# A change to a kernel

A Trainium2 kernel in Tile. Each change is traced through the code before it is run; then its result is given, and at the end why.

## The inputs

From the reference program:

~~~python
D_MODEL = 1024
BATCH = 1
SEQ = 2048
DEPTH = 1
HEAD_DIM = 64
SWA_Q_HEADS = 8
SWA_KV_HEADS = 2
SWA_GROUP = SWA_Q_HEADS // SWA_KV_HEADS
SWA_WINDOW = 128
SB_HEADS = 8
BLOCK = 128
N_EXPERTS = 32
N_GROUPS = 8
EXPERTS_PER_GROUP = N_EXPERTS // N_GROUPS
TOP_K = 2
D_EXPERT = 512
MOE_BLOCK = 128
LN_EPS = 1e-5
DEEPNORM_ALPHA = (2 * DEPTH) ** 0.25
DEEPNORM_BETA = (8 * DEPTH) ** -0.25
PROJ_SIZES = (SWA_Q_HEADS * HEAD_DIM, SWA_KV_HEADS * HEAD_DIM, SWA_KV_HEADS * HEAD_DIM,
              SB_HEADS * HEAD_DIM, SB_HEADS * HEAD_DIM, SB_HEADS * HEAD_DIM,
              D_MODEL, D_MODEL)
VALUE_SLOTS = (2, 5)
kernel_name = "hybrid_swa_stickbreak_groupmoe_deepnorm"
_drawn_inputs = setup_inputs
def setup_inputs(seed: int = 0) -> dict:
    key = jax.random.key(seed)
    ks = jax.random.split(key, 16)
    n_in = sum(PROJ_SIZES)
    col_scale = jnp.concatenate([
        jnp.full((n,), DEEPNORM_BETA if i in VALUE_SLOTS else 1.0, jnp.float32)
        for i, n in enumerate(PROJ_SIZES)])
    d_a = SWA_Q_HEADS * HEAD_DIM
    d_b = SB_HEADS * HEAD_DIM
    nrm = lambda k, shape: jax.random.normal(k, shape, jnp.float32)
    return {
        "x": nrm(ks[0], (BATCH, SEQ, D_MODEL)),
        "w_in": nrm(ks[1], (DEPTH, D_MODEL, n_in)) * (D_MODEL ** -0.5) * col_scale,
        "b_in": 0.02 * nrm(ks[2], (DEPTH, n_in)),
        "attn_sinks": nrm(ks[3], (DEPTH, SWA_Q_HEADS)),
        "w_branch_a": nrm(ks[4], (DEPTH, d_a, D_MODEL)) * (d_a ** -0.5) * DEEPNORM_BETA,
        "w_branch_b": nrm(ks[5], (DEPTH, d_b, D_MODEL)) * (d_b ** -0.5) * DEEPNORM_BETA,
        "w_out": nrm(ks[6], (DEPTH, D_MODEL, D_MODEL)) * (D_MODEL ** -0.5) * DEEPNORM_BETA,
        "ln1_g": 1.0 + 0.02 * nrm(ks[7], (DEPTH, D_MODEL)),
        "ln1_b": 0.02 * nrm(ks[8], (DEPTH, D_MODEL)),
        "w_router": nrm(ks[9], (D_MODEL, N_EXPERTS)) * (D_MODEL ** -0.5),
        "router_bias": 0.01 * nrm(ks[10], (N_EXPERTS,)),
        "w_gate": nrm(ks[11], (DEPTH, N_EXPERTS, D_MODEL, D_EXPERT)) * (D_MODEL ** -0.5),
        "w_up": nrm(ks[12], (DEPTH, N_EXPERTS, D_MODEL, D_EXPERT)) * (D_MODEL ** -0.5) * DEEPNORM_BETA,
        "w_down": nrm(ks[13], (DEPTH, N_EXPERTS, D_EXPERT, D_MODEL)) * (D_EXPERT ** -0.5) * DEEPNORM_BETA,
        "ln2_g": 1.0 + 0.02 * nrm(ks[14], (DEPTH, D_MODEL)),
        "ln2_b": 0.02 * nrm(ks[15], (DEPTH, D_MODEL)),
    }
def setup_inputs(seed=0):
    import zlib
    import numpy as np
    out = dict(_drawn_inputs(seed))
    spreads = {}
    factors = {'b_in': 4.62, 'attn_sinks': 5.38, 'ln2_g': 2.873, 'ln2_b': 2.865}
    for name, (base, spread) in spreads.items():
        noise = np.random.default_rng([zlib.crc32(name.encode()), seed]).standard_normal(out[name].shape)
        drawn = base * np.exp(spread * noise) if base else spread * noise
        out[name] = __import__('jax').numpy.asarray(drawn.astype(out[name].dtype))
    for name, factor in factors.items():
        out[name] = (out[name] * factor).astype(out[name].dtype)
    return out
~~~

## The kernel

This version passes the check below. Parts that the changes do not touch are left out, as marked.

~~~python
import bisect
from contextlib import ExitStack
import numpy as np
import concourse.bass as bass
from concourse.bass import ds
import concourse.tile as tile
from concourse import mybir
from concourse._compat import with_exitstack
F32 = mybir.dt.float32
F32R = mybir.dt.float32r
BF16 = mybir.dt.bfloat16
I32 = mybir.dt.int32
AF = mybir.ActivationFunctionType
OP = mybir.AluOpType
AX = mybir.AxisListType
PSUM = bass.MemoryType.PSUM
T = 2048
D = 1024
KD = 8
HD = 64
HALF = 1024
BLK = 128
NEG = -1.0e30
ROWS = T + 128
CAPB = 192
GRP = (0, 6, 1, 5, 2, 3, 4, 7)
WIDE = (4, 3, 2, 2, 2, 1, 0, 0)
MIX = {4: (0, 1, 2, 3), 3: (0, 3, 1, 2), 2: (0, 2, 1, 3), 1: (1, 0, 2, 3), 0: (0, 1, 2, 3)}
SLOT = [4 * p + r for p in GRP for r in MIX[WIDE[p]]]
BIG = [r < WIDE[p] for p in GRP for r in MIX[WIDE[p]]]
DONE = (1, 3, 5, 7, 9, 11, 14, 16)
NOV = 32
TROW = 33 * ROWS // 128
SYNC = mybir.DependencyInfo(mybir.DependencyClass.Sync, mybir.DependencyReason.DATA)
NOSYNC = mybir.DependencyInfo(mybir.DependencyClass.NoSync, mybir.DependencyReason.DATA)
NPACE = 32 * 48
LEAD = 12.5
LEAD_END = -4.0
ALPHA = 2.0 ** 0.25
EPS = 1e-5
class Layer:
    def __init__(self, ctx, tc, io, scr):
        self.ctx, self.tc, self.nc = ctx, tc, tc.nc
        self.io, self.scr = io, scr
        self.sb = ctx.enter_context(tc.tile_pool(name="sb", bufs=1))
        self.ps = ctx.enter_context(tc.tile_pool(name="ps", bufs=1, space=PSUM))
        self.n = 0
        self.work, self.mark_w, self.mark_i = 0.0, [], []
    BUFS = {"X": 8, "V": 5, "A": 2, "R": 2, "F": 5, "G": 4, "H": 6, "Y": 2, "C": 2, "Z": 3, "B": 4}
    WORDS = {"X": 2048, "V": 2048, "A": 2048, "R": 2056, "F": 1024, "G": 512, "H": 512, "Y": 1024, "C": 256,
             "Z": 1024, "B": 128}
    def t(self, tag, shape, dt=F32, name=None):
        self.n += 1
        w = int(np.prod(shape[1:]))
        assert w <= self.WORDS[tag], (tag, shape)
        return self.sb.tile(shape, dt, name=f"{name or tag}_{self.n}", tag=tag, bufs=self.BUFS[tag])
    def p(self, tag, shape, dt=F32):
        self.n += 1
        return self.ps.tile(shape, dt, name=f"p{tag}_{self.n}", tag=tag, bufs=2)
    def c(self, name, shape, dt=F32, tag=None):
        return self.sb.tile(shape, dt, name=name, tag=tag or name, bufs=1)
    def split(self, src, hi, lo, lo_eng=None):
        nc = self.nc
        nc.scalar.activation(hi, src, AF.Copy)
        (lo_eng or nc.vector).tensor_tensor(lo, src, hi, op=OP.subtract)
    def consts(self):
        nc, io = self.nc, self.io
        ji = self.ji = self.c("ji", [128, 128], I32)
        nc.gpsimd.iota(ji, pattern=[[1, 128]], base=0, channel_multiplier=-1)
        self.ident = self.c("ident", [128, 128])
        nc.vector.tensor_scalar(self.ident, ji, 0.0, None, op0=OP.is_equal)
# ... lines 72 to 74 left out
        nc.vector.tensor_scalar(self.negmask, ji, 0.0, NEG, op0=OP.is_ge, op1=OP.mult)
        self.binT = self.c("binT", [128, 29])
        nc.sync.dma_start(self.binT, io["binT"])
        self.sinks = self.c("sinks", [128, 8])
    def late_consts(self):
        nc, io = self.nc, self.io
        self.bv = self.t("R", [128, 640], F32, "bv")
        nc.sync.dma_start(self.bv, io["bv"].to_broadcast([128, 640]))
        nc.sync.dma_start(self.sinks, io["sinks"].to_broadcast([128, 8]))
        self.ab = self.t("R", [128, 8, 256], F32, "ab")
        nc.sync.dma_start(self.ab, io["alibi"])
    def first_loads(self, j):
        nc = self.nc
        src = self.io["xT"].rearrange("(k p) t -> p k t", p=128)
        wh = self.t("F", [128, KD, 128], F32R, "wh")
        wl = self.t("F", [128, KD, 128], F32R, "wl")
        hi = [self.t("X", [128, 4, 512], F32R, "xh") for _ in range(2)]
        lo = [self.t("X", [128, 4, 512], F32R, "xl") for _ in range(2)]
        for k in range(KD):
            if k % 4 == 0:
                st = self.t("Z", [128, 4, 128], F32, "ws")
                nc.sync.dma_start(st, self.io["w_in"][j][:, k:k + 4])
                self.split(st, wh[:, k:k + 4], wl[:, k:k + 4])
            st = self.t("H", [128, 512], F32, "xs")
# ... lines 99 to 102 left out
    def load_x(self, c):
        nc = self.nc
        hi, lo = [], []
        for q in range(2):
            hi.append(self.t("X", [128, 4, 512], F32R, "xh"))
            lo.append(self.t("X", [128, 4, 512], F32R, "xl"))
        src = self.io["xT"].rearrange("(k p) t -> p k t", p=128)
        for k in range(0, KD, 2):
            st = self.t("Z", [128, 2, 512], F32, "xs")
# ... lines 112 to 115 left out
    def load_w(self, j, tag="F"):
        nc = self.nc
        st = self.t("Z", [128, KD, 128], F32, "ws")
        nc.sync.dma_start(st, self.io["w_in"][j])
        if tag == "F":
            wh = self.t("F", [128, KD, 128], F32R, "wh")
            wl = self.t("F", [128, KD, 128], F32R, "wl")
        else:
            w = self.t(tag, [128, 2, KD, 128], F32R, "w")
            wh, wl = w[:, 0], w[:, 1]
        self.split(st, wh, wl)
        return wh, wl
    def proj(self, ps, w, x, pace=None):
        nc = self.nc
        ins = []
# ... lines 131 to 136 left out
        if pace is not None:
            for i, q in enumerate(ins):
# ... lines 139 to 141 left out
                if j >= 0:
                    self.tc.add_manual_dep(q.ins, self.mark_i[j].ins.name, NOSYNC, reason="order")
    def qk_tile(self, j, c, x, w):
        nc = self.nc
        ps = self.p("mm", [128, 512])
        self.proj(ps, w, x)
        hi = self.t("G", [128, 512], F32R, "qkh")
        lo = self.t("G", [128, 512], F32R, "qkl")
        b = self.binT[:, j:j + 1]
        nc.scalar.activation(hi, ps, AF.Identity, bias=b)
        nc.vector.scalar_tensor_tensor(lo, ps, b, hi, op0=OP.add, op1=OP.subtract)
        cs = slice(c * 512, (c + 1) * 512)
        nc.sync.dma_start(self.scr["qkh"][j * 128:(j + 1) * 128, cs], hi.bitcast(F32))
        nc.sync.dma_start(self.scr["qkl"][j * 128:(j + 1) * 128, cs], lo.bitcast(F32))
    def v_weights(self, g):
        nc = self.nc
        wv = self.io["w_v"]
# ... lines 159 to 172 left out
        for tb in range(4):
# ... lines 174 to 189 left out
    def load_k(self, row, k0, k1):
        nc = self.nc
        kt = self.t("V", [128, k1 - k0], F32R, "kt")
        nc.sync.dma_start(kt[0:64, :].bitcast(F32), self.scr["qkh"][row:row + 64, k0:k1])
        nc.sync.dma_start(kt[64:128, :].bitcast(F32), self.scr["qkl"][row:row + 64, k0:k1])
        return kt
    def load_v(self, hd, b0, b1):
        vt = self.t("V", [128, b1 - b0, 128], F32R, "vt")
        self.nc.sync.dma_start(vt.bitcast(F32), self.scr["v"][hd, :, b0:b1, :])
        return vt
    def load_q(self, row, q0, q1):
        nc = self.nc
        qt = self.t("V", [128, 2, q1 - q0], F32R, "qt")
        for s, nm in ((0, "qkh"), (1, "qkl")):
            for r in range(2):
                nc.sync.dma_start(qt[r * 64:(r + 1) * 64, s, :].bitcast(F32), self.scr[nm][row:row + 64, q0:q1])
        return qt
    def score(self, z, qt, q0, kt, k0, n, last=True):
        nc = self.nc
        nc.tensor.matmul(z, qt[:, 0, q0:q0 + 128], kt[:, k0:k0 + n], start=True, stop=False)
        return nc.tensor.matmul(z, qt[:, 1, q0:q0 + 128], kt[:, k0:k0 + n], start=False, stop=last)
    def swa(self, half, g, pr):
        nc = self.nc
        b0 = half * 8
# ... lines 214 to 219 left out
        for i in range(8):
# ... lines 221 to 230 left out
            st = self.sb.tile([128, 6, 2], F32, name=f"st{self.n}", tag="st", bufs=4)
# ... lines 232 to 262 left out
    def combine(self, y, o):
        nc = self.nc
        t = self.t("C", [64, 2, 128], F32, "oc")
        nc.scalar.activation(t, o[64:128], AF.Copy)
        return nc.vector.tensor_tensor(y, o[0:64], t, op=OP.add)
    def sb_head(self, half, h):
        nc = self.nc
        b0 = half * 8
# ... lines 271 to 326 left out
    def gate_tile(self, j, c, x, pace, w):
        nc = self.nc
        ps = self.p("mm", [128, 512])
        self.proj(ps, w, x, pace)
        sg = self.t("G", [128, 512], F32, "sg")
        nc.scalar.activation(sg, ps, AF.Sigmoid, bias=self.binT[:, 13 + j:14 + j])
        nc.sync.dma_start(self.scr["gate"][j * 128:(j + 1) * 128, c * 512:(c + 1) * 512], sg)
    def gates(self, xs, w):
        ws = {(0, 0): w}
        seq = []
        for h in range(2):
            for j in range(0, 16, 2):
                a, b = [(h, j, 0), (h, j, 1)], [(h, j + 1, 0), (h, j + 1, 1)]
                seq += [a[0], b[0], a[1], b[1]] if (h, j) in ((0, 14), (1, 0)) else a + b
        for i, (h, j, ci) in enumerate(seq):
            if (h, j) not in ws:
                ws[h, j] = self.load_w(13 + j)
            self.gate_tile(j, 2 - 2 * h + ci, xs[ci], i * 24, ws[h, j])
            if h == 0 and not any(q[0] == 0 and q[2] == ci for q in seq[i + 1:]):
                xs[ci] = self.load_x(ci)
    def small(self, shape, dt=F32):
        self.n += 1
        return self.sb.tile(shape, dt, name=f"sm_{self.n}", tag="sm" + str(int(np.prod(shape[1:]))),
                            bufs=4 if np.prod(shape[1:]) < 16 else 2 if np.prod(shape[1:]) < 64 else 1)
    def b(self, shape, dt=F32):
        return self.t("B", shape, dt)
    def norm_consts(self, i):
        nc = self.nc
        gb = self.t("V" if i == 1 else "R", [128, 2, D], F32, "gb")
        nc.sync.dma_start(gb[:, 0, :], self.io[f"ln{i}_g"].to_broadcast([128, D]))
        nc.sync.dma_start(gb[:, 1, :], self.io[f"ln{i}_b"].to_broadcast([128, D]))
        return gb
    def rstd(self, var, n=1):
        v = self.nc.vector
        q = (self.small if n < 3 else self.b)([128, 5, n])
        x, hx, w, y = (q[:, i] for i in range(4))
        v.tensor_scalar(x, var, EPS, None, op0=OP.add)
        v.tensor_scalar(y.bitcast(I32), x.bitcast(I32), 1, None, op0=OP.logical_shift_right)
        v.tensor_scalar(hx, var, EPS, 0.5, op0=OP.add, op1=OP.mult)
        v.tensor_scalar(y.bitcast(I32), y.bitcast(I32), -1.0, float(0x5f3759df), op0=OP.mult, op1=OP.add)
        for i in range(3):
            if n == 1:
                v.scalar_tensor_tensor(w, y, hx, y, op0=OP.mult, op1=OP.mult)
            else:
                v.tensor_tensor(w, y, y, op=OP.mult)
                v.tensor_tensor(w, w, hx, op=OP.mult)
            v.scalar_tensor_tensor(y, w, 1.5, y, op0=OP.subtract, op1=OP.mult, reverse0=True)
        return y
    def moments(self, st):
        mv = self.small([128, 2])
        self.nc.vector.bn_aggr(mv, st)
        return mv[:, 0:1], mv[:, 1:2]
    def tail_setup(self):
        nc = self.nc
        io = self.io
# ... lines 382 to 395 left out
        self.io8 = self.c("io8", [128, 8])
        nc.gpsimd.iota(self.io8, pattern=[[1, 8]], base=-8, channel_multiplier=0, allow_small_or_imprecise_dtypes=True)
        self.tri = self.c("tri", [128, 128], BF16, "negmask")
        nc.vector.tensor_scalar(self.tri, self.ji, 0.0, None, op0=OP.is_gt)
        self.ones = self.c("ones", [128, 128], BF16, "identb")
        nc.vector.memset(self.ones, 1.0)
        self.run = self.c("run", [128, 32], BF16)
        nc.vector.memset(self.run, 0.0)
        self.tok = self.c("tok", [128, 16, 2], I32)
        nc.gpsimd.memset(self.tok, 0)
        nc.gpsimd.iota(self.tok[:, :, 0], pattern=[[128, 16]], base=0, channel_multiplier=1)
        self.irow = self.c("irow", [128, 32])
        nc.gpsimd.iota(self.irow, pattern=[[1, 32]], base=1, channel_multiplier=0, allow_small_or_imprecise_dtypes=True)
        self.icol = self.c("icol", [32, 1])
        nc.gpsimd.iota(self.icol, pattern=[[0, 1]], base=0, channel_multiplier=1, allow_small_or_imprecise_dtypes=True)
        self.lt = self.c("lt", [32, 32])
        nc.vector.tensor_scalar(self.lt, self.ji[0:32, 0:32], 0.0, None, op0=OP.is_lt)
        self.gc = self.c("gc", [128, 96])
        nc.sync.dma_start(self.gc, io["groups"].to_broadcast([128, 96]))
        self.ogs = self.c("ogs", [128, 16, 8], BF16)
        self.grk = self.c("grk", [128, 16], F32, "sinks")
        self.scats = []
        pi = self.t("H", [128, 256], I32, "padi")
        nc.gpsimd.iota(pi, pattern=[[1, 256]], base=0, channel_multiplier=TROW)
        nc.vector.tensor_scalar(pi, pi, 127, None, op0=OP.bitwise_and)
        pad = self.t("H", [128, 256, 2], I32, "pad")
        nc.vector.memset(pad, 0)
        nc.vector.tensor_scalar(pad[:, :, 0], pi, float(T), None, op0=OP.add)
        tv = self.scr["tab"].rearrange("(p r) v -> p r v", r=TROW)
        for i in range(0, TROW, 256):
            n = min(256, TROW - i)
            nc.sync.dma_start(tv[:, i:i + n, :], pad[:, :n, :])
        zz = self.t("Z", [128, D], F32, "zero")
        nc.vector.memset(zz, 0.0)
        nc.sync.dma_start(self.scr["x1"][T:T + 128], zz)
        nc.sync.dma_start(self.scr["y"][T:T + 128], zz)
    def out_weights(self):
        nc = self.nc
        self.woh, self.wol = [], []
        src = self.io["w_out"].rearrange("(k p) n -> p k n", p=128)
        for k0 in range(0, KD, 2):
            wh = self.t("X", [128, 2, D], F32R, "woh")
            wl = self.t("X", [128, 2, D], F32R, "wol")
            for k in range(2):
                st = self.t("Z", [128, D], F32, "wos")
                nc.sync.dma_start(st, src[:, k0 + k, :])
                self.split(st, wh[:, k, :], wl[:, k, :])
            self.woh.append(wh)
            self.wol.append(wl)
    def tail_chunk(self, c):
        nc = self.nc
        cs = slice(c * 512, (c + 1) * 512)
        yh, yl = [], []
        for q in range(2):
            hi = self.t("V", [128, 4, 512], F32R, "yh")
            lo = self.t("V", [128, 4, 512], F32R, "yl")
            m = 1 if c else 2
            for k in range(0, 4, m):
                st = self.t("H" if m == 1 else "Z", [128, m, 512], F32, "yst")
                r = (q * 4 + k) * 128
                nc.sync.dma_start(st, self.scr["yT"][r:r + m * 128, cs].rearrange("(k p) t -> p k t", p=128))
                self.split(st, hi[:, k:k + m, :], lo[:, k:k + m, :])
            yh.append(hi)
            yl.append(lo)
        if c == 0:
            self.out_weights()
        mh = [self.t("A", [128, 4, 512], F32R, "mh") for _ in range(2)]
        ml = [self.t("R", [128, 4, 512], F32R, "ml") for _ in range(2)]
        for n in range(8):
# ... lines 465 to 470 left out
            for q in range(2):
                ps = self.p("mm", [128, 512])
                for k in range(4):
                    nc.tensor.matmul(ps, wh[:, q, k, :], yh[q][:, k, :], start=k == 0, stop=False)
                    nc.tensor.matmul(ps, wh[:, q, k, :], yl[q][:, k, :], start=False, stop=False)
                    nc.tensor.matmul(ps, wl[:, q, k, :], yh[q][:, k, :], start=False, stop=k == 3)
                g = self.t("G", [128, 512], F32, "gl")
                r = (q * 8 + n) * 128
                nc.sync.dma_start(g, self.scr["gate"][r:r + 128, cs])
                nc.vector.tensor_tensor(g, ps, g, op=OP.mult)
                ms.append(g)
            nc.gpsimd.tensor_tensor(ms[0], ms[0], ms[1], op=OP.add)
            self.split(ms[0], mh[n // 4][:, n % 4, :], ml[n // 4][:, n % 4, :])
        def rows(g0, g1):
            aff = self.t("C", [128, g1 - g0, 32])
            for tb in range(g0, g1):
                self.tail_rows(c, tb, mh, ml, aff[:, tb - g0, :])
            return g0, g1, aff
        def route(g0, g1, aff):
            nc.scalar.activation(aff, aff, AF.Sigmoid)
            self.route(c * 4 + g0, g1 - g0, aff, c == 3 and g1 == 4)
        if c < 3:
            route(*rows(0, 4))
        else:
            for g in ((0, 1), (1, 3), (3, 4)):
                route(*rows(*g))
    def tail_rows(self, c, tb, mh, ml, aff):
        nc = self.nc
        rows = slice(c * 512 + tb * 128, c * 512 + (tb + 1) * 128)
        z = self.t("Z", [128, D], F32, "z")
        nc.sync.dma_start(z, self.io["x"][rows])
        st = self.small([128, 2, 6])
        ts = slice(tb * 128, (tb + 1) * 128)
        for nh in range(2):
            ns = slice(nh * 512, (nh + 1) * 512)
            ps = self.p("z", [128, 512])
            for k in range(KD):
                h, l = mh[k // 4][:, k % 4, ts], ml[k // 4][:, k % 4, ts]
                wh, wl = self.woh[k // 2][:, k % 2, ns], self.wol[k // 2][:, k % 2, ns]
                nc.tensor.matmul(ps, h, wh, start=k == 0, stop=False)
                nc.tensor.matmul(ps, h, wl, start=False, stop=False)
                nc.tensor.matmul(ps, l, wh, start=False, stop=k == KD - 1)
# ... lines 513 to 532 left out
    def logits(self, z, tag):
# ... lines 534 to 548 left out
        return lg
    def route(self, b0, n, aff, last):
        nc = self.nc
        v = nc.vector
# ... lines 553 to 565 left out
        v.tensor_reduce(cnt, cmp, axis=AX.X, op=OP.add)
# ... lines 567 to 593 left out
        v.tensor_reduce(sm, ex, axis=AX.X, op=OP.add)
# ... lines 595 to 605 left out
        v.scalar_tensor_tensor(dst, i2, float(ROWS), r2, op0=OP.mult, op1=OP.add)
# ... lines 607 to 660 left out
    def token_list(self):
# ... lines 662 to 668 left out
        inc, exc, base = (k[:, 2].rearrange("p (i g) -> p i g", g=8)[:, i] for i in range(3))
# ... lines 670 to 676 left out
        v.tensor_tensor(m, nb[:, None, :].to_broadcast(sh), nb[:, :, None].to_broadcast(sh), op=OP.is_gt)
        v.tensor_reduce(rank, m, axis=AX.X, op=OP.add)
        v.tensor_tensor(o, self.gc[:, 72:80, None].to_broadcast(sh), rank[:, None, :].to_broadcast(sh), op=OP.is_equal)
        v.tensor_tensor(m, o, tok[:, None, :].to_broadcast(sh), op=OP.mult)
        v.tensor_reduce(cnt, m, axis=AX.X, op=OP.add)
        v.tensor_tensor_scan(inc, cnt, cnt, 0.0, op0=OP.add, op1=OP.bypass)
        v.tensor_tensor(exc, inc, cnt, op=OP.subtract)
        v.tensor_tensor(m, o, exc[:, :, None].to_broadcast(sh), op=OP.mult)
        v.tensor_reduce(base, m.rearrange("p q g -> p g q"), axis=AX.X, op=OP.add)
        f = self.b([128, 16, 8])
        v.tensor_tensor(f, self.ogs, base[:, None, :].to_broadcast([128, 16, 8]), op=OP.mult)
        g = self.b([128, 4, 16])
        v.tensor_reduce(g[:, 0], f, axis=AX.X, op=OP.add)
        v.tensor_tensor(g[:, 0], g[:, 0], self.grk, op=OP.add)
        dst = g[:, 1].bitcast(I32)
        v.tensor_scalar(dst, g[:, 0], 0.5, None, op0=OP.mult)
        late = g[:, 2, 0:8]
        self.late = self.c("late", [1, 2])
        v.tensor_tensor(late, inc, self.gc[:, 80:88], op=OP.is_lt)
        v.tensor_reduce(self.late[:, 0:1], late[0:1], axis=AX.X, op=OP.add)
        prev = []
        for t in range(16):
            st = nc.gpsimd.indirect_dma_start(
                out=self.scr["list"], out_offset=bass.IndirectOffsetOnAxis(ap=dst[:, t:t + 1], axis=0),
                in_=self.tok[:, t, :], in_offset=None)
            for p in prev:
                self.tc.declare_no_dep(st.ins, p.ins, reason="rows of another token")
            prev.append(st)
        self.lst = self.c("lst", [128, 16, 2], I32, "binT")
        nc.sync.dma_start(self.lst, self.scr["list"].rearrange("(b p) v -> p b v", p=128))
    def overflow_list(self):
        nc = self.nc
        v = nc.vector
        w = self.b([32, 3, 32])
        n, inc, exc = (w[:, i] for i in range(3))
        x = self.b([32, 4, 32])
        a, m, b, junk = (x[:, i] for i in range(4))
        ni = self.t("C", [32, 32], I32)
        cap = self.gc[0:32, 32:64]
        v.tensor_tensor(a, self.srt[:, 1], cap, op=OP.subtract)
        v.tensor_scalar(a, a, 0.0, 127.0, op0=OP.max, op1=OP.add)
        v.tensor_copy(ni, a)
        v.tensor_scalar(ni, ni, 7, None, op0=OP.logical_shift_right)
        v.tensor_copy(n, ni)
        v.tensor_tensor_scan(inc, n, n, 0.0, op0=OP.add, op1=OP.bypass)
        v.tensor_tensor(exc, inc, n, op=OP.subtract)
        self.ovn = self.c("ovn", [1, 2], I32)
        v.tensor_copy(self.ovn[:, 0:1], inc[0:1, 31:32])
        v.tensor_tensor(self.late[:, 1:2], self.late[:, 0:1], inc[0:1, 31:32], op=OP.add)
        v.tensor_scalar(self.ovn[:, 1:2], self.late[:, 1:2], 1.0, 16.0, op0=OP.min, op1=OP.mult)
        v.tensor_scalar(m, exc, self.icol, None, op0=OP.is_le)
        v.scalar_tensor_tensor(m, inc, self.icol, m, op0=OP.is_gt, op1=OP.mult)
        v.scalar_tensor_tensor(b, exc, -128.0, cap, op0=OP.mult, op1=OP.add)
        r = self.small([32, 6])
        v.scalar_tensor_tensor(junk, m, 1.0, self.srt[:, 0], op0=OP.mult, op1=OP.mult, accum_out=r[:, 0:1])
        v.scalar_tensor_tensor(junk, m, 1.0, b, op0=OP.mult, op1=OP.mult, accum_out=r[:, 1:2])
        v.scalar_tensor_tensor(r[:, 2:3], self.icol, 128.0, r[:, 1:2], op0=OP.mult, op1=OP.add)
        v.tensor_scalar(r[:, 3:4], r[:, 0:1], 1.0, float(ROWS), op0=OP.add, op1=OP.mult)
        v.tensor_tensor(r[:, 4:5], r[:, 2:3], r[:, 3:4], op=OP.add)
        v.tensor_scalar(r[:, 5:6], r[:, 4:5], float(33 * ROWS - 128), None, op0=OP.min)
        po = self.p("o", [1, 2, 32])
        nc.tensor.matmul(po[:, 0], r[:, 0:1], self.ident[0:32, 0:32], start=True, stop=True)
        nc.tensor.matmul(po[:, 1], r[:, 5:6], self.ident[0:32, 0:32], start=True, stop=True)
        self.ove = self.c("ove", [1, 2, NOV], I32)
        v.tensor_copy(self.ove, po)
    def prep(self, e, row, big):
        nc = self.nc
        S = {"e": e, "w": []}
        tb = [self.sb.tile([q, 2], I32, name=f"tb{self.n}_{q}", tag="tb", bufs=8) for q in (128, 64)[:1 + big]]
        self.n += 1
        S["read"] = nc.sync.dma_start(tb[0], self.scr["tab"][ds(row, 128)])
        if big:
            S["read"] = nc.sync.dma_start(tb[1], self.scr["tab"][ds(row + 128, 64)])
        S["tb"] = tb
        xr = []
        for i, q in enumerate((128, 64)[:len(tb)]):
            xg = self.t("Z", [q, D], F32, "xg")
            S["gather"] = nc.gpsimd.indirect_dma_start(
                out=xg, out_offset=None, in_=self.scr["x1"],
                in_offset=bass.IndirectOffsetOnAxis(ap=tb[i][:, 0:1], axis=0))
            xr.append(xg)
        xt = self.t("A", [128, 2, KD, 128], F32R, "xt")
        for q in range(2):
            pt = self.p("aT", [128, 4, 128])
            for k in range(4):
                nc.tensor.transpose(pt[:, k, :], xr[0][:, (q * 4 + k) * 128:(q * 4 + k + 1) * 128], self.ident)
            self.split(pt, xt[:, 0, q * 4:(q + 1) * 4, :], xt[:, 1, q * 4:(q + 1) * 4, :])
        S["xt"] = xt
        if big:
            x3 = self.x3s[:, self.turn % 2]
            self.turn += 1
            pt = self.p("aT", [128, KD, 64])
            for k in range(KD):
                nc.tensor.transpose(pt[:, k, :], xr[1][:, k * 128:(k + 1) * 128], self.ident[0:64, 0:64])
            self.split(pt, x3[:, :, 0, :], x3[:, :, 1, :])
            S["x3"] = x3
        return S
    def weights(self, name, e, i, lo_eng=None, after=None, sync=True):
        nc = self.nc
        st = self.t("V", [128, 2048], F32, "ws")
        d = nc.sync.dma_start(st, self.io[name][ds(e, 1), :, i * 2048:(i + 1) * 2048].rearrange("o p n -> p (o n)"))
        if after is not None:
            self.tc.add_manual_dep(d.ins, after.ins.name, SYNC if sync else NOSYNC, reason="order")
        wh = self.t("X", [128, 2, 2, 512], F32R, "wh")
        wl = self.t("X", [128, 2, 2, 512], F32R, "wl")
        self.split(st, wh.rearrange("p a b n -> p (a b n)"), wl.rearrange("p a b n -> p (a b n)"), lo_eng)
        return wh, wl
    def gate_up(self, S):
        nc = self.nc
        big = "x3" in S
        ps = [self.p("mm", [128, 512]) for _ in range(2)]
        p3 = [self.p("z", [128, 512]) for _ in range(2)] if big else None
        for c in range(4):
            wh, wl = S["w"][c] if c < len(S["w"]) else self.weights("w_gu", S["e"], c)
            for kk in range(2):
                k = 2 * c + kk
                a, z = k == 0, k == KD - 1
                xh, xl = S["xt"][:, 0, k, :], S["xt"][:, 1, k, :]
                for u in range(2):
                    nc.tensor.matmul(ps[u], xh, wh[:, kk, u, :], start=a, stop=False)
                for u in range(2):
                    nc.tensor.matmul(ps[u], xl, wh[:, kk, u, :], start=False, stop=False)
                if big:
                    x3 = S["x3"][:, k].rearrange("p a b -> p (a b)")
                    for u in range(2):
                        nc.tensor.matmul(p3[u], x3, wh[:, kk, u, :], start=a, stop=False)
                    for u in range(2):
                        nc.tensor.matmul(p3[u], x3, wl[:, kk, u, :], start=False, stop=z)
                for u in range(2):
                    nc.tensor.matmul(ps[u], xh, wl[:, kk, u, :], start=False, stop=z)
        S["ps"], S["p3"] = ps, p3
    def hidden(self, S):
        nc = self.nc
        h = self.t("H", [128, 512], F32, "h")
        nc.scalar.activation(h, S["ps"][0], AF.Silu)
        nc.vector.tensor_tensor(h, h, S["ps"][1], op=OP.mult)
        if S["p3"]:
            gu = []
            for u in range(2):
                t = self.t("H", [64, 512], F32, "gu")
                nc.scalar.activation(t, S["p3"][u][64:128], AF.Copy)
                nc.vector.tensor_tensor(t, S["p3"][u][0:64], t, op=OP.add)
                gu.append(t)
            nc.scalar.activation(gu[0], gu[0], AF.Silu)
            nc.vector.scalar_tensor_tensor(gu[0], gu[0], S["tb"][1][:, 1:2].bitcast(F32), gu[1], op0=OP.mult, op1=OP.mult)
        ht = self.t("F", [128, 2, 4, 128], F32R, "ht")
        pt = self.p("aT", [128, 4, 128])
        for k in range(4):
            nc.tensor.transpose(pt[:, k, :], h[:, k * 128:(k + 1) * 128], self.ident)
        self.split(pt, ht[:, 0], ht[:, 1])
        S["ht"] = ht
        if S["p3"]:
            h3 = self.t("G", [128, 4, 2, 64], F32R, "h3")
            pt = self.p("aT", [128, 4, 64])
            for k in range(4):
                nc.tensor.transpose(pt[:, k, :], gu[0][:, k * 128:(k + 1) * 128], self.ident[0:64, 0:64])
            self.split(pt, h3[:, :, 0, :], h3[:, :, 1, :])
            S["h3"] = h3
    def down(self, S):
        nc = self.nc
        big = "h3" in S
        ws = [self.weights("w_dn", S["e"], c) for c in range(2)]
        g = S["tb"][0][:, 1:2].bitcast(F32)
        y = self.t("F", [128, D], F32, "y")
        y3 = self.t("Y", [64, D], F32, "y3") if big else None
        for nh in range(2):
            ns = slice(nh * 512, (nh + 1) * 512)
            po = self.p("o", [128, 512])
            for f in range(4):
                wh, wl = (w[:, f % 2, nh, :] for w in ws[f // 2])
                nc.tensor.matmul(po, S["ht"][:, 0, f, :], wh, start=f == 0, stop=False)
                nc.tensor.matmul(po, S["ht"][:, 1, f, :], wh, start=False, stop=False)
                nc.tensor.matmul(po, S["ht"][:, 0, f, :], wl, start=False, stop=f == 3)
            nc.scalar.activation(y[:, ns], po, AF.Copy, scale=g)
            if big:
                p3 = self.p("o", [128, 512])
                for f in range(4):
                    wh, wl = (w[:, f % 2, nh, :] for w in ws[f // 2])
                    h3 = S["h3"][:, f].rearrange("p a b -> p (a b)")
                    nc.tensor.matmul(p3, h3, wh, start=f == 0, stop=False)
                    nc.tensor.matmul(p3, h3, wl, start=False, stop=f == 3)
                nc.scalar.activation(y3[:, ns], p3[64:128], AF.Copy)
                nc.vector.tensor_tensor(y3[:, ns], p3[0:64], y3[:, ns], op=OP.add)
        for t, yy in zip(S["tb"], (y, y3)):
            nc.gpsimd.indirect_dma_start(out=self.scr["y"], out_offset=bass.IndirectOffsetOnAxis(ap=t[:, 0:1], axis=0),
                                         in_=yy, in_offset=None, compute_op=OP.add)
    def fence(self, i):
        m = self.nc.gpsimd.memset(self.small([128, 1]), 0.0)
        self.tc.add_manual_dep(m.ins, i.ins.name, NOSYNC, reason="order")
        return m
    def experts(self):
        nc = self.nc
        def expert(i):
            return nc.sync.value_load(self.eid[0:1, i:i + 1], min_val=0, max_val=31)
        def start(i, e=None):
            e = expert(i) if e is None else e
            return self.prep(e, e * ROWS + ROWS, BIG[i])
        self.gb = self.norm_consts(2)
        self.x3s, self.turn = self.t("R", [128, 2, KD, 2, 64], F32R, "x3"), 0
        e = expert(0)
        w = [self.weights("w_gu", e, 0, after=self.fence(self.scats[-1]))]
        cur, nxt, old = start(0, e), start(1), None
        w.append(self.weights("w_gu", e, 1, after=nxt["read"], sync=False))
        w.append(self.weights("w_gu", e, 2, after=self.fence(nxt["gather"])))
        cur["w"] = w
        when = {}
        for q, (b0, b1) in enumerate(zip((0,) + DONE, DONE)):
            for b in range(b0, b1):
                when.setdefault(4 * q + 5 + 2 * (b - b0) if q < 6 else 4 * q + 5 + b - b0, []).append(b)
        for i in range(32):
            if i:
                nxt = start(i + 1) if i < 31 else None
            rows = [self.norm_load(b) for b in when.get(i, ())]
            self.gate_up(cur)
            self.hidden(cur)
            for r in rows:
                self.norm_rows(r, "D")
            if old is not None:
                self.down(old)
            old, cur = cur, nxt
            if i == 1:
                self.token_list()
            if i == 8:
                self.overflow_list()
        self.down(old)
        rows = [self.norm_load(b) for b in (14, 15)]
        for r, how in zip(rows, "DA"):
            self.norm_rows(r, how)
    def norm_load(self, b):
        z = self.t("Y", [128, D], F32, "fz")
        at = bass.IndirectOffsetOnAxis(ap=self.lst[:, b, 0:1], axis=0)
        self.nc.gpsimd.indirect_dma_start(out=z, out_offset=None, in_=self.scr["y"], in_offset=at)
        return z, at
    def norm_rows(self, r, how):
        z, at = r
        self.norm(z, how)
        self.nc.gpsimd.indirect_dma_start(out=self.io["out"], out_offset=at, in_=z, in_offset=None)
    def norm(self, x, how):
        nc = self.nc
        g, b = self.gb[:, 0, :], self.gb[:, 1, :]
        if how == "D":
            st = self.small([128, 2, 6])
            for h in range(2):
                nc.vector.bn_stats(st[:, h, :], x[:, h * 512:(h + 1) * 512])
            mean, var = self.moments(st)
            rs = self.rstd(var)
            nc.vector.scalar_tensor_tensor(x, x, mean, g, op0=OP.subtract, op1=OP.mult)
            nc.vector.scalar_tensor_tensor(x, x, rs, b, op0=OP.mult, op1=OP.add)
            return
        y = self.t("F", [128, D], F32, "fy")
        sm = self.small([128, 5])
        nc.scalar.activation(y, x, AF.Copy, accum_out=sm[:, 0:1])
        nc.vector.tensor_scalar(sm[:, 1:2], sm[:, 0:1], -1.0 / D, None, op0=OP.mult)
        nc.scalar.activation(y, x, AF.Square, bias=sm[:, 1:2], accum_out=sm[:, 2:3])
        nc.vector.tensor_scalar(sm[:, 3:4], sm[:, 2:3], 1.0 / D, None, op0=OP.mult)
        rs = self.rstd(sm[:, 3:4])
        nc.vector.tensor_tensor(sm[:, 4:5], sm[:, 1:2], rs, op=OP.mult)
        nc.scalar.activation(x, x, AF.Identity, bias=sm[:, 4:5], scale=rs)
        nc.vector.tensor_tensor(x, x, g, op=OP.mult)
        nc.vector.tensor_tensor(x, x, b, op=OP.add)
    def finish(self, out):
        nc, tc = self.nc, self.tc
        n = nc.values_load(self.ovn[0:1, 0:1], min_val=0, max_val=NOV)
        again = nc.values_load(self.ovn[0:1, 1:2], min_val=0, max_val=16)
        with tc.For_i(0, n, 1) as i:
            e = nc.sync.value_load(self.ove[0:1, 0, ds(i, 1)], min_val=0, max_val=31)
            r = nc.sync.value_load(self.ove[0:1, 1, ds(i, 1)], min_val=0, max_val=33 * ROWS - 128)
            S = self.prep(e, r, False)
            self.gate_up(S)
            self.hidden(S)
            self.down(S)
        with tc.For_i(0, again, 1) as i:
            z = self.t("Y", [128, D], F32, "fz")
            nc.sync.dma_start(z, self.scr["y"][ds(i * 128, 128)])
            self.norm(z, "D")
            nc.sync.dma_start(out[ds(i * 128, 128)], z)
def scratch(nc, kind="Internal"):
    d = {}
    for name, shape, dt in (
            ("qkh", [1664, T], F32), ("qkl", [1664, T], F32), ("v", [10, 128, 16, 128], F32),
            ("yT", [1024, T], F32), ("gate", [2048, T], F32), ("tab", [33 * ROWS, 2], I32), ("list", [T, 2], I32),
            ("x1", [T + 128, D], F32), ("y", [T + 128, D], F32)):
        d[name] = nc.dram_tensor("scr_" + name, shape, dt, kind=kind).ap()
    return d
@with_exitstack
def layer_kernel(ctx, tc, io, scr, stop=None):
    L = Layer(ctx, tc, io, scr)
    w, x0 = L.first_loads(4)
    ws = {4: w}
    for half in range(2):
        ca, cb = 2 * half, 2 * half + 1
        ws[0] = ws.get(0) or L.load_w(0)
        if half == 0:
            ws[1] = L.load_w(1, "V")
            L.consts()
            xs = [x0, L.load_x(1)]
            L.late_consts()
            early = (4, 0, 1)
        else:
            xs = [x0, L.load_x(cb)]
            early = (4, 0)
        for ci in range(2):
            for j in early:
                L.qk_tile(j, ca + ci, xs[ci], ws[j])
        def tile(j):
            w = ws.get(j) or L.load_w(j)
            L.qk_tile(j, ca, xs[0], w)
            L.qk_tile(j, cb, xs[1], w)
# ... lines 985 to 987 left out
        ws = {2: L.load_w(2)}
        wv = L.v_weights(0)
        L.v_part(0, ca, xs[0], wv)
        L.v_part(0, cb, xs[1], wv)
        L.swa(half, 0, 0)
        L.swa(half, 0, 1)
# ... lines 994 to 998 left out
        for j in range(5, 13):
            tile(j)
        ws = {4: L.load_w(4)} if half == 0 else {13: L.load_w(13)}
        wv = L.v_weights(1)
        L.v_part(1, ca, xs[0], wv)
        if half == 0:
            x0 = L.load_x(2)
        L.v_part(1, cb, xs[1], wv)
        if half == 0:
            L.swa(half, 1, 0)
# ... lines 1009 to 1022 left out
    L.experts()
    L.finish(io["out"])
def host_inputs(inputs):
    g = lambda n: np.asarray(inputs[n])
    x = g("x")[0]
    w = g("w_in")[0]
    b = g("b_in")[0]
    qk = [(0, 512), (512, 640), (768, 1280), (1280, 1792), (2304, 3328), (3328, 4352)]
    cols = np.concatenate([np.arange(a, e) for a, e in qk])
    vcols = np.concatenate([np.arange(640, 768), np.arange(1792, 2304)])
    wq = w[:, cols].reshape(8, 128, 29, 128).transpose(2, 1, 0, 3)
    wv = w[:, vcols].reshape(8, 128, 2, 320).transpose(1, 2, 0, 3)
    i = np.arange(128)[:, None]
    j = np.arange(256)[None, :]
    dist = (i + 128 - j).astype(np.float32)
    ok = (dist >= 0) & (dist < 128)
    al = np.stack([np.where(ok, -np.float32(2.0 ** -(h + 1)) * dist, np.float32(NEG)) for h in range(8)], 1)
    grp = np.zeros((1, 96), np.float32)
    grp[0, 0:32] = SLOT
    grp[0, 64:72] = 7 - np.arange(8)
    grp[0, 72:80] = GRP
    grp[0, 80:88] = 256 * np.array(DONE)
    grp[0, 32:64] = np.where(BIG, CAPB, 128)
    d = {
        "groups": grp, "xT": x.T, "w_in": wq, "w_v": wv, "binT": b[cols].reshape(29, 128).T, "bv": b[vcols][None],
        "sinks": g("attn_sinks"), "alibi": al.astype(np.float32), "x": x,
        "w_br": np.stack([g("w_branch_a")[0], g("w_branch_b")[0]]).reshape(2, 4, 128, 8, 128).transpose(3, 2, 0, 1, 4),
        "w_out": g("w_out")[0], "w_router": g("w_router"), "rbias": g("router_bias")[None],
        "ln1_g": g("ln1_g"), "ln1_b": g("ln1_b"), "ln1_bT": g("ln1_b").reshape(8, 128).T, "ln2_g": g("ln2_g"), "ln2_b": g("ln2_b"),
        "w_gu": np.stack([g("w_gate")[0], g("w_up")[0]], 2).reshape(32, 8, 128, 2, 512).transpose(0, 2, 1, 3, 4)
        .reshape(32, 128, 8192),
        "w_dn": g("w_down")[0].reshape(32, 4, 128, 1024).transpose(0, 2, 1, 3).reshape(32, 128, 4096),
    }
    return {k: np.ascontiguousarray(v) for k, v in d.items()}
def kernel(**inputs):
    import concourse.bacc as bacc
    from concourse.bass_utils import run_bass_kernel_spmd
    nc = bacc.Bacc("TRN2", target_bir_lowering=False, num_devices=1)
    arrays, io = {}, {}
    for name, a in host_inputs(inputs).items():
        arrays["in_" + name] = a
        io[name] = nc.dram_tensor("in_" + name, a.shape, mybir.dt.from_np(a.dtype), kind="ExternalInput").ap()
    io["out"] = nc.dram_tensor("out_0", [T, D], F32, kind="ExternalOutput").ap()
    with tile.TileContext(nc, schedule_with_timeline_sim=True) as tc:
        layer_kernel(tc, io, scratch(nc))
    r = run_bass_kernel_spmd(nc, [arrays], core_ids=[0])
    return r.results[0]["out_0"].reshape(1, T, D)
~~~

## The check

Each version is built for the chip and then run in the instruction-level simulator with its race detector on. The run must end, and the outputs must be finite and agree with the reference within bounds. A version can fail by a data race, a semaphore race, a deadlock, NaN or inf, wrong values, a read of memory that it has not written, or a refusal by the build. The simulator fills memory that was never written with NaN and refuses most reads of bytes that still belong to an earlier tile. Tile gives a tile its slot at its first write; tiles of one tag take their slots in the order in which the code first writes them, while other ready work may be reordered; a deadlock over slots is found when the kernel is built. The race detector takes semaphore waits and drains, with what follows from them, as order. Queue order serves between TensorE's matmuls and transposes, except in the row-tile case below; on another engine it does not order a compute instruction's write after an earlier compute instruction's read, whatever the distance. It also counts as data races, when nothing orders them, two engines on one PSUM bank and 32-partition quadrant, reads included; two matmuls from different row tiles of one tiling mode into one bank and quadrant; and two Pool instructions in which different Q7 cores both read or both write the same 16 partitions, the cores being counted from each operand's start partition. A wait on an engine's compute instruction covers its earlier compute instructions. Most reads of SBUF or PSUM bytes last written under another tensor's name are refused, padding included.

## Change 1, to the kernel above

~~~diff
--- before.py
+++ after.py
@@ -23,14 +23,21 @@
 NEG = -1.0e30
 ROWS = T + 128
 CAPB = 192
-GRP = (0, 6, 1, 5, 2, 3, 4, 7)
+GRP = (0, 6, 1, 7, 2, 5, 3, 4)
 WIDE = (4, 3, 2, 2, 2, 1, 0, 0)
-MIX = {4: (0, 1, 2, 3), 3: (0, 3, 1, 2), 2: (0, 2, 1, 3), 1: (1, 0, 2, 3), 0: (0, 1, 2, 3)}
-SLOT = [4 * p + r for p in GRP for r in MIX[WIDE[p]]]
-BIG = [r < WIDE[p] for p in GRP for r in MIX[WIDE[p]]]
-DONE = (1, 3, 5, 7, 9, 11, 14, 16)
+MIX = (((0, 0), (6, 0), (0, 1), (6, 1), (0, 2), (6, 2), (0, 3), (6, 3)),
+       ((1, 0), (7, 0), (7, 1), (1, 1), (7, 2), (1, 2), (1, 3), (7, 3)),
+       ((2, 0), (5, 1), (2, 1), (2, 2), (5, 0), (2, 3), (5, 2), (5, 3)),
+       ((3, 0), (3, 2), (3, 1), (3, 3)),
+       ((4, 0), (4, 2), (4, 1), (4, 3)))
+SLOT = [4 * p + r for m in MIX for p, r in m]
+BIG = [r < WIDE[p] for m in MIX for p, r in m]
+PART = [p for m in MIX for p, _ in m]
+STAGE = [i for i, m in enumerate(MIX) for _ in m]
+DONE = (3, 7, 11, 13, 16)
+NEED = (0, 3, 3, 7, 7, 11, 13, 16)
 NOV = 32
-TROW = 33 * ROWS // 128
+PADS = 8 * 192
 SYNC = mybir.DependencyInfo(mybir.DependencyClass.Sync, mybir.DependencyReason.DATA)
 NOSYNC = mybir.DependencyInfo(mybir.DependencyClass.NoSync, mybir.DependencyReason.DATA)
 NPACE = 32 * 48
@@ -415,20 +422,11 @@
         self.ogs = self.c("ogs", [128, 16, 8], BF16)
         self.grk = self.c("grk", [128, 16], F32, "sinks")
         self.scats = []
-        pi = self.t("H", [128, 256], I32, "padi")
-        nc.gpsimd.iota(pi, pattern=[[1, 256]], base=0, channel_multiplier=TROW)
-        nc.vector.tensor_scalar(pi, pi, 127, None, op0=OP.bitwise_and)
-        pad = self.t("H", [128, 256, 2], I32, "pad")
-        nc.vector.memset(pad, 0)
-        nc.vector.tensor_scalar(pad[:, :, 0], pi, float(T), None, op0=OP.add)
-        tv = self.scr["tab"].rearrange("(p r) v -> p r v", r=TROW)
-        for i in range(0, TROW, 256):
-            n = min(256, TROW - i)
-            nc.sync.dma_start(tv[:, i:i + n, :], pad[:, :n, :])
+        nc.sync.dma_start(self.scr["tab"].rearrange("(p r) v -> p (r v)", p=128), io["pads"])
         zz = self.t("Z", [128, D], F32, "zero")
         nc.vector.memset(zz, 0.0)
-        nc.sync.dma_start(self.scr["x1"][T:T + 128], zz)
-        nc.sync.dma_start(self.scr["y"][T:T + 128], zz)
+        for i in range(T, T + PADS, 128):
+            nc.sync.dma_start(self.scr["y"][i:i + 128], zz)
     def out_weights(self):
         nc = self.nc
         self.woh, self.wol = [], []
@@ -753,7 +751,7 @@
             xg = self.t("Z", [q, D], F32, "xg")
             S["gather"] = nc.gpsimd.indirect_dma_start(
                 out=xg, out_offset=None, in_=self.scr["x1"],
-                in_offset=bass.IndirectOffsetOnAxis(ap=tb[i][:, 0:1], axis=0))
+                in_offset=bass.IndirectOffsetOnAxis(ap=tb[i][:, 0:1], axis=0), bounds_check=T - 1, oob_is_err=False)
             xr.append(xg)
         xt = self.t("A", [128, 2, KD, 128], F32R, "xt")
         for q in range(2):
@@ -857,9 +855,20 @@
                     nc.tensor.matmul(p3, h3, wl, start=False, stop=f == 3)
                 nc.scalar.activation(y3[:, ns], p3[64:128], AF.Copy)
                 nc.vector.tensor_tensor(y3[:, ns], p3[0:64], y3[:, ns], op=OP.add)
+        new = []
         for t, yy in zip(S["tb"], (y, y3)):
-            nc.gpsimd.indirect_dma_start(out=self.scr["y"], out_offset=bass.IndirectOffsetOnAxis(ap=t[:, 0:1], axis=0),
-                                         in_=yy, in_offset=None, compute_op=OP.add)
+            st = nc.gpsimd.indirect_dma_start(out=self.scr["y"], out_offset=bass.IndirectOffsetOnAxis(ap=t[:, 0:1], axis=0),
+                                              in_=yy, in_offset=None, compute_op=OP.add)
+            if "slot" in S:
+                for part, o in self.sums:
+                    if part != PART[S["slot"]]:
+                        self.tc.declare_no_dep(st.ins, o.ins, reason="rows of another group")
+                for o in self.reads:
+                    self.tc.declare_no_dep(st.ins, o.ins, reason="rows of another group")
+                for o in new:
+                    self.tc.declare_no_dep(st.ins, o.ins, reason="rows of another token")
+                new.append(st)
+        self.sums += [(PART[S["slot"]], o) for o in new]
     def fence(self, i):
         m = self.nc.gpsimd.memset(self.small([128, 1]), 0.0)
         self.tc.add_manual_dep(m.ins, i.ins.name, NOSYNC, reason="order")
@@ -870,7 +879,9 @@
             return nc.sync.value_load(self.eid[0:1, i:i + 1], min_val=0, max_val=31)
         def start(i, e=None):
             e = expert(i) if e is None else e
-            return self.prep(e, e * ROWS + ROWS, BIG[i])
+            S = self.prep(e, e * ROWS + ROWS, BIG[i])
+            S["slot"] = i
+            return S
         self.gb = self.norm_consts(2)
         self.x3s, self.turn = self.t("R", [128, 2, KD, 2, 64], F32R, "x3"), 0
         e = expert(0)
@@ -879,14 +890,16 @@
         w.append(self.weights("w_gu", e, 1, after=nxt["read"], sync=False))
         w.append(self.weights("w_gu", e, 2, after=self.fence(nxt["gather"])))
         cur["w"] = w
+        self.sums, self.reads, self.rows = [], [], []
         when = {}
-        for q, (b0, b1) in enumerate(zip((0,) + DONE, DONE)):
+        for q, (b0, b1) in enumerate(zip((0,) + DONE[:-1], DONE[:-1])):
+            last = max(i for i in range(32) if STAGE[i] == q)
             for b in range(b0, b1):
-                when.setdefault(4 * q + 5 + 2 * (b - b0) if q < 6 else 4 * q + 5 + b - b0, []).append(b)
+                when.setdefault(last + 3 + (2 if q < 3 else 1) * (b - b0), []).append((q, b))
         for i in range(32):
             if i:
                 nxt = start(i + 1) if i < 31 else None
-            rows = [self.norm_load(b) for b in when.get(i, ())]
+            rows = [self.norm_load(b, q) for q, b in when.get(i, ())]
             self.gate_up(cur)
             self.hidden(cur)
             for r in rows:
@@ -899,18 +912,26 @@
             if i == 8:
                 self.overflow_list()
         self.down(old)
-        rows = [self.norm_load(b) for b in (14, 15)]
-        for r, how in zip(rows, "DA"):
+        rows = [self.norm_load(b, 4, t) for b, t in zip(range(DONE[-2], 16), "YYZ")]
+        for r, how in zip(rows, "ADD"):
             self.norm_rows(r, how)
-    def norm_load(self, b):
-        z = self.t("Y", [128, D], F32, "fz")
+    def norm_load(self, b, stage, tag="Y"):
+        z = self.t(tag, [128, D], F32, "fz")
         at = bass.IndirectOffsetOnAxis(ap=self.lst[:, b, 0:1], axis=0)
-        self.nc.gpsimd.indirect_dma_start(out=z, out_offset=None, in_=self.scr["y"], in_offset=at)
+        g = self.nc.gpsimd.indirect_dma_start(out=z, out_offset=None, in_=self.scr["y"], in_offset=at)
+        done = {PART[i] for i in range(32) if STAGE[i] <= stage}
+        for part, o in self.sums:
+            if part not in done:
+                self.tc.declare_no_dep(g.ins, o.ins, reason="rows of another group")
+        self.reads.append(g)
         return z, at
     def norm_rows(self, r, how):
         z, at = r
         self.norm(z, how)
-        self.nc.gpsimd.indirect_dma_start(out=self.io["out"], out_offset=at, in_=z, in_offset=None)
+        st = self.nc.gpsimd.indirect_dma_start(out=self.io["out"], out_offset=at, in_=z, in_offset=None)
+        for o in self.rows:
+            self.tc.declare_no_dep(st.ins, o.ins, reason="rows of another token")
+        self.rows.append(st)
     def norm(self, x, how):
         nc = self.nc
         g, b = self.gb[:, 0, :], self.gb[:, 1, :]
@@ -955,7 +976,7 @@
     for name, shape, dt in (
             ("qkh", [1664, T], F32), ("qkl", [1664, T], F32), ("v", [10, 128, 16, 128], F32),
             ("yT", [1024, T], F32), ("gate", [2048, T], F32), ("tab", [33 * ROWS, 2], I32), ("list", [T, 2], I32),
-            ("x1", [T + 128, D], F32), ("y", [T + 128, D], F32)):
+            ("x1", [T, D], F32), ("y", [T + PADS, D], F32)):
         d[name] = nc.dram_tensor("scr_" + name, shape, dt, kind=kind).ap()
     return d
 @with_exitstack
@@ -1041,10 +1062,14 @@
     grp[0, 0:32] = SLOT
     grp[0, 64:72] = 7 - np.arange(8)
     grp[0, 72:80] = GRP
-    grp[0, 80:88] = 256 * np.array(DONE)
+    grp[0, 80:88] = 256 * np.array(NEED)
     grp[0, 32:64] = np.where(BIG, CAPB, 128)
+    pads = np.zeros((33 * ROWS, 2), np.int32)
+    r = np.arange(33 * ROWS)
+    pads[:, 0] = T + (np.maximum(r // ROWS, 1) - 1) // 4 * 192 + r % ROWS % 192
+    pads = pads.reshape(128, -1)
     d = {
-        "groups": grp, "xT": x.T, "w_in": wq, "w_v": wv, "binT": b[cols].reshape(29, 128).T, "bv": b[vcols][None],
+        "groups": grp, "pads": pads, "xT": x.T, "w_in": wq, "w_v": wv, "binT": b[cols].reshape(29, 128).T, "bv": b[vcols][None],
         "sinks": g("attn_sinks"), "alibi": al.astype(np.float32), "x": x,
         "w_br": np.stack([g("w_branch_a")[0], g("w_branch_b")[0]]).reshape(2, 4, 128, 8, 128).transpose(3, 2, 0, 1, 4),
         "w_out": g("w_out")[0], "w_router": g("w_router"), "rbias": g("router_bias")[None],
~~~

### Trace

1. The diff, in order.
- Constants: `GRP`, `MIX`, `SLOT`, `BIG` and `DONE` change; `PART`, `STAGE`, `NEED` and `PADS = 1536` are new; `TROW` goes.
- `tail_setup`: the two H tiles `padi` and `pad` go; `tab` is filled by a DRAM-to-DRAM copy from `io["pads"]`; twelve copies of `zz` fill y rows 2048..3583; the x1 pad rows are no longer written.
- `prep`: the gather from x1 gets `bounds_check=T - 1, oob_is_err=False`.
- `down`: dependencies between scatter-adds into y are dropped by group; `self.sums` records them.
- `experts`: `S["slot"]`, three lists, a new `when`, and a last pass over blocks 13..15 with tags Y, Y, Z.
- `norm_load` and `norm_rows`: stage argument, dropped dependencies on y and out.
- `scratch`: x1 becomes [2048, 1024] and y becomes [3584, 1024].
- `host_inputs`: `NEED` replaces `DONE` in columns 80..87; `pads` is new.

2. Constants. `MIX` has rows of 8, 8, 8, 4, 4 entries, 32 in all. Parts 0,6 are stage 0; 1,7 stage 1; 2,5 stage 2; 3 stage 3; 4 stage 4. Each part has ranks 0..3 once. `GRP` lists the parts in that stage order, so the cumulative counts compared with `256 * NEED` are of the finishing order: 3 blocks after part 6, 7 after part 7, 11 after part 5, 13 after part 3, 16 after part 4. This agrees with `DONE`.

3. `pads`. There are 33 * 2176 = 71808 rows; 71808 / 128 = 561, so the host array is [128, 1122] int32 and the view `p (r v)` is [128, 561 * 2]. The shapes meet. `prep` reads from `e * ROWS + ROWS`, block e+1, where the value is T + (e // 4) * 192 + offset % 192. Offsets 0..191 are distinct, and an overflow window of 128 is distinct modulo 192. The greatest value is 2048 + 7*192 + 191 = 3583, the last row of y. No destination index goes out of bounds, and no tile repeats a pad row.

4. Who initialises y's new rows? `range(T, T + PADS, 128)` gives 2048, 2176, ..., 3456: twelve blocks of 128, covering 2048..3583. The accumulates there start from zero. Rows below T are written in code partly left out (`tail_rows`).

5. The gather. Can a pad index leave rows of `xg` unwritten? Indices at or above 2048 are beyond the bound and not an error, so those rows keep what the Z slot held. Earlier Z tiles such as `z`, `wos` and `zero` fill [128, 1024] words, so those physical bytes have been written. The pad gate in `tab` column 1 is 0, and finite rows scaled by it give zeros. Whether the simulator counts a skipped row as belonging to `xg` is something the printed lines do not decide, and the Trainium skill does not say. It remains a risk, not a finding.

6. Scatter-adds in `down`. The Trainium skill's DMA page warns that an accumulate beside another access of the same bytes may lose a write. Dropped pairs are of different parts, or of the two tiles of one expert. Parts map to different router groups, whose pad rows are separate by step 3; real tokens are taken as belonging to one group, as `ogs` and `base` use them. Two experts of one part keep their dependency. In `finish`, S has no "slot", so `new` is empty and `PART[S["slot"]]` in the comprehension is not evaluated.

7. `norm_load` against pending sums. Iteration i calls `down` for slot i-1 after its loads. Stage 0 ends at slot 7, and its first load is at i = 10, when slots up to 8 have been issued. The dependency is kept on every part in `done`. Later sums that drop `self.reads` come from later stages. The ordering closes when `late` is zero.

8. Does `when` reach every block? `zip((0,) + DONE[:-1], DONE[:-1])` gives (0,3), (3,7), (7,11), (11,13), and the step is `(2 if q < 3 else 1)`.
- q = 0, last = 7: blocks 0, 1, 2 at 10, 12, 14.
- q = 1, last = 15: blocks 3..6 at 18, 20, 22, 24.
- q = 2, last = 23: blocks 7, 8, 9, 10 at 26, 28, 30, 32.
- q = 3, last = 27: blocks 11, 12 at 30, 31.
The loop is `for i in range(32)`, whose last trip is 31. Key 32 is never looked up.

9. Is block 10 taken elsewhere? The closing pass is `range(DONE[-2], 16)` = 13, 14, 15. The old code also had keys above 31, but for blocks 14 and 15, which its closing pass named. Here block 10 falls between the two. Its 128 tokens have no `norm_rows`, so no scatter to `out` for their rows.

10. Can `finish` rescue it? The second loop runs `again` times, and `again` is `min(late + overflow blocks, 1) * 16`. Without a late group or an overflow block it is 0, the case the capacities and `NEED` are laid out for. If either count were positive, all 16 blocks would be rewritten and the gap hidden. The counts depend on the drawn routing, which the printed lines do not fix.

11. Remaining places. At i = 30 the loads are blocks 9 and 11: two Y tiles for two slots; a `y3` waits for their scatter, which is issued before the following `down`. The closing pass takes Y, Y, Z with the Z slots free after the last `prep`. Block 13 uses `how` "A" and one F tile. `out` scatters name different tokens.

12. Weighing. The missing block 10 is fixed by arithmetic on every schedule and escapes only if `again` is 16. Its 128 output rows are then never written, and memory never written is filled with NaN, so the output would not be finite. The skipped gather rows of step 5 are a second, undecided risk that would show earlier as a refused read. The forecast is NaN in the output.

Verdict before the run: it produces NaN or inf (chance of passing: 10 in 100).

### Result

The version produced NaN or inf.

~~~text
output 0 (1, 2048, 1024): relative error nan (under 2e-2 is asked for); farthest at (0, 6, 0): nan for -3.041050910949707; 131072 of 2097152 elements are not finite
~~~

## Trying a fix

Steps 8 and 9 found it. The message's 131072 elements are 128 rows of 1024, exactly block 10, filed under key 32. A repair must file it at 31 or earlier; spacing stage 2 by one iteration does so without a fourth tile in the closing pass.

~~~diff
--- before.py
+++ after.py
@@ -896,5 +896,5 @@
             last = max(i for i in range(32) if STAGE[i] == q)
             for b in range(b0, b1):
-                when.setdefault(last + 3 + (2 if q < 3 else 1) * (b - b0), []).append((q, b))
+                when.setdefault(last + 3 + (2 if q < 2 else 1) * (b - b0), []).append((q, b))
         for i in range(32):
             if i:
~~~

Stage 2 now loads blocks 7 to 10 at 26 to 29, and stage 3 keeps 30 and 31, so every block from 0 to 12 is taken once, one per iteration. Slot 23's sums are issued at 24, before the first of these loads. Tag Y keeps its two slots and never gets two loads in one iteration. The remaining risk is a race among the moved loads, or wrong values that the NaN hid, though the message counts only block 10's elements as not finite. Chance of passing: 90 in 100.

The patched version passed the check.

The run confirms that, with stage 2 at keys 26 to 29, the missing block alone made the output non-finite; the patched version was not run on a chip. It cures the fault: every block from 0 to 12 now has a visited key. The try's "must file it at 31 or earlier" was too strict: naming block 10 in the closing pass, with a fourth tile there, would also have handled it. It adds no declared order and gives up only the two-iteration spacing of stage 2. The bounded gather stayed in and passed here; no other place to mend shows in the printed lines.

## Why change 1 failed

When `again` is 0, every block needs either a key that the loop looks up or a place in the closing pass; this rule comes from the code, and the NaN fill of unwritten output from the stated check. Before the change, block 13 had the last visited key, 31, and the closing pass named 14 and 15, so no block fell between. A chip would also leave the 128 rows unwritten, so it would be harmed (not run).

The trace in hindsight. The forecast was right, and by the real cause: steps 8 and 9 decided it, and both hold. Step 10 left open whether `finish` would hide the gap; since NaN reached the output, `again` was evidently 0 for these inputs.

Step 5 left open whether a read of rows skipped by the bounded gather would be refused. The patched version keeps `bounds_check=T - 1, oob_is_err=False` and passed, so for these inputs neither a refusal nor a non-finite output came of it. Step 4 rested on left-out lines for y's token rows.

To carry over. When a change recomputes the trip at which deferred blocks are handled, list every key against the loop's last trip and the closing pass. A key that the loop never reaches, for a block that the closing pass does not name, drops that block without any error at build time.
